# A change to a kernel

A Trainium2 kernel in raw Bass. Each change is traced through the code before it is run; then its result is given, and at the end why.

## The inputs

From the reference program:

~~~python
D_MODEL = 1024
BATCH = 1
SEQ = 512
DEPTH = 1
PLE_DIM = 256
EPS = 1e-6
RET_HEADS = 4
RET_QK_DIM = 256
RET_V_DIM = 512
RET_CHUNK = 128
RET_ROPE_BASE = 10000.0
DIL_GROUPS = ((128, 1), (512, 4), (2048, 16))
DIL_SLOTS = 8
DIL_HEAD_DIM = 64
DIL_BLOCK = 128
ROPE_THETA = 500000.0
ROPE_DIM = DIL_HEAD_DIM // 4
D_FF = 4 * D_MODEL
RET_QK_W = RET_HEADS * RET_QK_DIM
RET_V_W = RET_HEADS * RET_V_DIM
DIL_HEADS = len(DIL_GROUPS) * DIL_SLOTS
DIL_W = DIL_HEADS * DIL_HEAD_DIM
DIL_OUT_W = DIL_SLOTS * DIL_HEAD_DIM
SPLITS = (RET_QK_W, RET_QK_W, RET_V_W, RET_V_W, DIL_W, DIL_W, DIL_W, D_MODEL, D_MODEL)
IN_W = RET_QK_W * 2 + RET_V_W * 2 + DIL_W * 3 + D_MODEL * 2
DEPTH_2 = 2
GRID_W = 64
CTX_LEN = 256
N_MIXERS = 4
ROPE_BASE = 10000.0
NORM_EPS = 1e-6
NEG_INF = -1e30
Q_BLOCK = 128
NA_HEADS = 16
NA_HEAD_DIM = D_MODEL // NA_HEADS
NA_WIN_ROWS = 8
NA_WIN_COLS = 16
RW_HEAD = 64
RW_HEADS = D_MODEL // RW_HEAD
RW_DECAY_LORA = 64
RW_ICLR_LORA = 64
RW_GATE_LORA = 128
def setup_inputs(seed=0):
    out = dict(first_inputs(seed))
    for name, value in second_inputs(seed + 1).items():
        if name != "x":
            out[name + "_2"] = value
    return out
def setup_inputs(seed=0):
    import zlib
    import numpy as np
    out = dict(_drawn_inputs(seed))
    spreads = {}
    factors = {'b_gate': 8.0,
     'g_post_mix': 4.268,
     'g_pre_mlp': 4.537,
     'g_post_mlp': 5.379,
     'g_pre_ple': 8.0,
     'b_ple_gate': 8.0,
     'g_post_ple': 5.427,
     'norm1_g_2': 3.559,
     'norm2_g_2': 4.53,
     'ada_b_2': 5.082,
     'na_q_g_2': 8.0,
     'na_k_g_2': 8.0,
     'na_rpb_2': 8.0,
     'rw_w1_2': 8.0,
     'rw_w2_2': 8.0,
     'rw_a0_2': 3.246,
     'rw_a1_2': 3.929,
     'rw_a2_2': 3.831,
     'rw_k_k_2': 11.959,
     'rw_ln_g_2': 22.198,
     'rw_ln_b_2': 64.0}
    for name, (base, spread) in spreads.items():
        noise = np.random.default_rng([zlib.crc32(name.encode()), seed]).standard_normal(out[name].shape)
        drawn = base * np.exp(spread * noise) if base else spread * noise
        out[name] = jnp.asarray(drawn.astype(out[name].dtype))
    for name, factor in factors.items():
        out[name] = (out[name] * factor).astype(out[name].dtype)
    return out
~~~

## The kernel

This version passes the check below. Parts that the changes do not touch are left out, as marked.

~~~python
from contextlib import ExitStack
import numpy as np
import concourse.bass as bass
from concourse import mybir
F32 = mybir.dt.float32
BF16 = mybir.dt.bfloat16
I32 = mybir.dt.int32
U32 = mybir.dt.uint32
ALU = mybir.AluOpType
ACT = mybir.ActivationFunctionType
AX = mybir.AxisListType.X
P = 128
D = 1024
KD = D // P
SEQ = 512
LT = SEQ // P
CTX = 256
CT = CTX // P
NT = LT + CT
TOK = SEQ + CTX
W = 512
# ... lines 22 to 33 left out
STRIP = 32
# ... lines 35 to 44 left out
CAP_L, CAP_C = 2 * SEQ // EXPERTS, 2 * CTX // EXPERTS
SLOTS = CAP_L + CAP_C
D_EXP = 1024
ROUTES = 4
RW_PAIRS = 8
CH = 64
# ... lines 51 to 54 left out
RW_STAGES = 6
GN_EPS = 64e-5
RPB_PAD = 32
RING = 3
SLOT = KD * W
# ... lines 60 to 69 left out
def constants():
# ... lines 71 to 95 left out
    kk = np.arange(STRIP)[None, :]
    for n, j in enumerate((0, 1, 3)):
        qcol = 16 * j + cc
        lo = np.clip(qcol - 8, 0, GRID - 16) - np.clip(16 * j - 8, 0, GRID - STRIP)
# ... lines 100 to 102 left out
    rows = np.stack([f, f // CAP_L, f // CAP_C], 1)
# ... lines 104 to 127 left out
        self.number, self.bank, self.width = number, bank, width
        self.engine, self.count, self.before = engine, count, before
class JobPlan:
    def __init__(self):
        self.jobs, self.at, self.holder, self.taken = {}, 0, [None] * 8, {"act": 0, "dve": 0}
# ... lines 133 to 138 left out
        before = [self.holder[bank + i] for i in range(width) if self.holder[bank + i]]
# ... lines 140 to 147 left out
MINORS = ("p1", "p6", "p5", "p7", "p2", "p4", "p3")
LAST_MINORS = ("p1", "p6", "p7", "p2", "p4", "p5", "p3")
HK, HW = KD // 2, W // 2
UPS, DOWN_PARTS = D_FF // W, D_FF // D
# ... lines 152 to 180 left out
    plan = JobPlan()
# ... lines 182 to 353 left out
def plan_recurrence(plan, norm):
# ... lines 355 to 413 left out
    plan.add("act", "rw_ot", RW_PAIRS - 1, bank=4)
    for n in range(2):
        for t in range(LT):
            plan.add("dve", "rw_o", n, t, bank=((5, 6, 7, 1), (0, 2, 3, 4))[n][t])
# ... lines 418 to 428 left out
def plan_weights(a):
    def square(w, n):
        return [(w[:, n * W:(n + 1) * W].rearrange("(k p) n -> p k n", p=P), 0, KD, W)]
    loads = []
    w_in = a["w_in"]
    for i, (g, kind) in enumerate(DIL_STEPS):
        c0 = COL_DIL + kind * DIL_GROUPS * W + g * W
        loads.append(("dil_proj", square(w_in[:, c0:c0 + W], 0), ("dil_proj", i, DIL_STRIDE - 1)))
    def modulation(l):
        for n in range(ADA_JOBS[l]):
            w = a["ada_w"][l][:, n * ADA_COLS[l]:(n + 1) * ADA_COLS[l]].rearrange("(k p) n -> p k n", p=P)
            loads.append(("ada", [(w, 0, KD, ADA_COLS[l])], ("ada", l, n)))
    modulation(0)
    for h in range(RET_HEADS):
        q, k = (w_in[:, c + h * RET_QK:c + (h + 1) * RET_QK].rearrange("(k p) n -> p k n", p=P) for c in (COL_RQ, COL_RK))
        loads.append(("ret_qk", [(q, 0, KD, RET_QK), (k, KD * RET_QK, KD, RET_QK)], ("ret_qk", h, "p3")))
        loads.append(("ret_v", square(w_in[:, COL_RV:], h), ("ret_v", h, "p3")))
        loads.append(("ret_g", square(w_in[:, COL_RG:], h), ("ret_g", h, "p3")))
    for n in range(2):
        loads.append(("mix_gate", square(w_in[:, COL_GATE:], n), ("mix_gate", 0, n, "p3")))
        loads.append(("mix_gate", square(w_in[:, COL_GATE + D:], n), ("mix_gate", 1, n, "p3")))
    for n in range(2):
        for half in range(2):
            loads.append(("mix_ret", square(a["w_ret_out"][half * D:(half + 1) * D], n), ("mix_ret", n, "p3") if half else None))
    loads.append(("mix_dil", [(a["w_dil_out"].rearrange("(k p) n -> p k n", p=P), 0, 4, D)], ("mix_dil", KD - 1)))
    for n in range(2):
        loads.append(("mix_o", square(a["w_o"], n), ("mix_o", n, "p3")))
    for n in range(D_FF // W):
        loads.append(("up", square(a["w_up"], n), ("up", n, "p3")))
    for n in range(2):
        for part in range(4):
            loads.append(("down", square(a["w_down"][part * D:(part + 1) * D], n), ("down", n, "p3") if part == 3 else None))
    for n in range(2):
        loads.append(("ple_gate", square(a["w_ple_gate"], n), ("ple_gate", n, LT - 1)))
    loads.append(("ple_in", [(a["w_ple_in"].rearrange("(k p) n -> p k n", p=P), 0, 2, D)], ("ple_in", 1, LT - 1)))
    for n in range(4):
        loads.append(("na_proj", square(a["na_w_qkv"], n), ("na_proj", (n + 1) * NT - 1)))
    for n in range(2):
        loads.append(("na_v", square(a["na_w_qkv"][:, 2 * D:], n), ("na_v", n, NT - 1)))
    modulation(1)
    for n in range(2):
        w = a["na_w_o"][:, n * W:(n + 1) * W].rearrange("(k p) n -> p k n", p=P)
        halves = [(w[:, k:k + KD // 2, :], k * W, KD // 2, W) for k in (0, KD // 2)]
        loads.append(("na_o", halves, ("na_o", n, NT - 1)))
    for q in "rkv":
        for n in range(2):
            loads.append(("rw_proj", square(a[f"rw_w_{q}"], n), ("rw_proj", q, n, (LT if q == "r" else NT) - 1)))
    for q in "wa":
        pieces = [(a[f"rw_{q}1"].rearrange("(k p) r -> p k r", p=P), 0, KD, 2 * CH),
                  (a[f"rw_{q}2"].rearrange("r (o d) -> r o d", o=1), KD * 2 * CH, 1, D)]
        pieces += [(a[f"rw_{q}0"][z].partition_broadcast(P).rearrange("p (o d) -> p o d", o=1), KD * 2 * CH + (1 + z) * D, 1, D) for z in range(2)]
# ... lines 480 to 488 stand in the diff
                  ("norm_g", 4 * KD), ("na_q_g", 1), ("na_k_g", 1), ("rw_mix", 6 * KD), ("cond", 2 * KD)):
    COLUMNS[_name] = (sum(n for _, n in COLUMNS.values()), _n)
N_COLUMNS = sum(n for _, n in COLUMNS.values())
def build(nc, a, out, debug=None):
    plan = plan_jobs()
    loads = plan_weights(a)
    ctx = ExitStack()
    signals = {}
    def sem(name):
        if name not in signals:
            signals[name] = nc.alloc_semaphore(name)
        return signals[name]
    def sb(name, *shape, dt=F32):
        return ctx.enter_context(nc.sbuf_tensor(name, [P, *shape], dt))
    h = sb("h", NT, D)
    ring = sb("ring", RING, SLOT)
    ident = sb("ident", P)
    ring_flat = ring[:, :, :].rearrange("p a b -> p (a b)")
# ... lines 507 to 510 left out
    ARENA = 32768
    arena = sb("arena", ARENA)
    class Carve:
        def __init__(self, at=0):
            self.at = at
        def take(self, *shape, dt=F32):
            n = int(np.prod(shape))
            assert self.at + n <= ARENA, (self.at, n)
            v = arena[:, self.at:self.at + n]
            self.at += n
            if dt != F32:
                v = v.bitcast(dt)
            names = "abcd"[:len(shape)]
            if len(shape) > 1:
                v = v.rearrange(f"p ({' '.join(names)}) -> p {' '.join(names)}", **dict(zip(names[1:], shape[1:])))
            return v
    def col(name, k=0):
        at, _ = COLUMNS[name]
        return cols[:, at + k:at + k + 1]
    def bank(job):
        lo = job.bank % 2 * W
        return psum[job.bank // 2][:, lo:lo + job.width * W]
# ... lines 533 to 539 left out
    def taken(eng, *key):
        eng.wait_ge(freed[plan[key].engine], plan[key].count)
# ... lines 542 to 549 left out
    def piece(i):
        return ring_flat[:, i % PIECES * PIECE:(i % PIECES + 1) * PIECE]
# ... lines 552 to 622 left out
    xn_na, hT_na = n.take(NT, D), n.take(KD, TOK)
    mod_rows = [junk[:, W:W + P]]
    n = Carve()
    naq = n.take(KD, TOK)
    n.take(KD, TOK)
    na_oT = hT_na
    nak = n.take(KD, TOK)
# ... lines 630 to 634 left out
    first_na, first_na_o = ([name for name, _, _ in loads].index(x) for x in ("na_proj", "na_o"))
    spare = ring[:, first_na % RING, SLOT // 2:SLOT].rearrange("p (e a b) -> p e a b", e=2, a=4)
    na_bias = [spare[:, 0], spare[:, 1], n.take(4, 2 * P), junk[:, :].rearrange("p (a b) -> p a b", a=4)]
    na_sh = arena[:, na_at:na_at + 2 * NA_BUFFERS * W].rearrange("p (b e k) -> p b e k", b=NA_BUFFERS, e=2)
    na_share = ring[:, (first_na + 1) % RING, SLOT // 2:SLOT // 2 + NA_BUFFERS * P].rearrange("p (b q) -> p b q", b=NA_BUFFERS)
    na_rows = ring[0:2, (first_na + 1) % RING, SLOT - ADA_COLS[1]:SLOT]
    na_ph = ring[:, (first_na + 2) % RING, SLOT // 2:SLOT].rearrange("p (b e k) -> p b e k", b=NA_BUFFERS, e=2)
    ada_rows = [[junk[:, b * P:(b + 1) * P] for b in range(2)], [n.take(ADA_COLS[1])[0:2, :], na_rows]]
    na_mask = n.take(3, 2 * P)
    mod_rows.append(na_s[:, 0, 0:P])
# ... lines 645 to 647 left out
    def half_size(*shape):
        v = n.take(int(np.prod(shape)) // 2).bitcast(BF16)
        names = "abcd"[:len(shape)]
        return v.rearrange(f"p ({' '.join(names)}) -> p {' '.join(names)}", **dict(zip(names[1:], shape[1:])))
    n = Carve()
    xn_moe = n.take(NT, D)
    hT_moe = n.take(KD, TOK)
# ... lines 655 to 669 left out
    selT = n.take(2, TOK)
# ... lines 671 to 678 left out
    y_gate, y_gate_c = n.take(W), n.take(QW)
    n = Carve()
    hT_rw = n.take(KD, TOK)
    xx = n.take(KD, TOK)
    xs = [n.take(KD, TOK), n.take(KD, TOK)]
    xn_rw = xs[1].rearrange("p k t -> p (k t)").rearrange("p (t d) -> p t d", d=D)
# ... lines 685 to 693 stand in the diff
    c_sum, c_sum_ex, c_ind = n.take(2, P), n.take(2, P), n.take(2)
# ... lines 695 to 701 stand in the diff
    RT = [[x[:, TOK + b * SEQ:TOK + (b + 1) * SEQ] for x in xT] for b in range(2)]
    tkT, tgv = [n.take(NT, P) for _ in range(2)], n.take(RW_STEPS, P)
    rbT, rtT = ([n.take(LT, 2, CH) for _ in range(2)] for _ in range(2))
    w_end = [[n.take(RW_STEPS) for _ in range(2)] for _ in range(2)]
# ... lines 706 to 717 stand in the diff
    rw_s = sb("rw_s", 48)
    n = Carve(ARENA - 4 * SEQ - 2 * D - D)
    rw_gate, rw_ot = n.take(D), n.take(2, W)
    def zT(f):
        return zT_lo[:, f, :] if f < 4 else zT_hi[:, f - 4, :]
    mod_dram = nc.dram_tensor("mod_dram", [2, 2, 6 * D], F32).ap()
    spill = {q: nc.dram_tensor(f"spill_{q}", [RW_PAIRS, P, LT if q in "rg" else NT, P], F32).ap()
             for q in ("r", "g", "k", "v", "w0", "w1", "a0", "a1")}
    x_dram = nc.dram_tensor("moe_x_dram", [TOK, D], F32).ap()
    y_dram = nc.dram_tensor("moe_y_dram", [TOK, D], F32).ap()
# ... lines 728 to 735 left out
    USES = list(NORMS)
    tiles_before = {u: sum(NORMS[x] for x in USES[:i]) for i, u in enumerate(USES)}
# ... lines 738 to 740 left out
    def norm_place(use, t):
        return tiles_before[use] + (NORM_ORDER[use].index(t) if use in NORM_ORDER else t) + 1
    def h_ready(eng, use, t):
        i = USES.index(use)
# ... lines 745 to 755 left out
            eng.wait_ge(sem("rw_added"), LT + t + 1)
    def ada_parts(l):
        n = ADA_COLS[l] // ADA_WAYS
        return [(P // ADA_WAYS * j, slice(j * n, (j + 1) * n)) for j in range(ADA_WAYS)]
# ... lines 760 to 774 left out
    halved_loads = [i for i, (name, _, _) in enumerate(loads) if name in HALVED_NAMES]
    def weight_quarters(s):
        i = halved_loads[s]
        assert loads[i][0] == HALVED[s][0][0], s
        if loads[i][0] == "ret_qk":
# ... lines 780 to 785 left out
    def sums_of(name):
        return 4 * TOKEN_SUMS.index(name)
    def two(x):
        return x.rearrange("p (a b) -> p a b", a=2)
    def spilled_jobs():
        for q in "rkv":
            for n in range(2):
                for t in range(LT if q == "r" else NT):
                    yield q, n, t, ("rw_proj", q, n, t)
# ... lines 795 to 802 left out
    EARLY, LATE = ("k", "w0", "w1", "a0", "a1", "r"), ("v", "g")
    def early_landed(eng, p):
        eng.wait_ge(sem(f"rw_early_landed_{p % 2}"), 16 * (len(EARLY) + 1) * (p // 2 + 1))
    def late_landed(eng, p):
        eng.wait_ge(sem(f"rw_late_landed_{p % 2}"), 16 * (len(LATE) + 1) * (p // 2 + 1))
    low_slot = {q: [name for name, _, _ in loads].index(f"rw_low_{q}") % RING for q in "wa"}
    def halves(x, lv, z):
        return x.rearrange("p j h (a two b) -> p j h a two b", two=2, b=1 << lv)[:, :, :, :, z, :]
    def by_two(x):
        return x.rearrange("p h j s -> p h (j s)")
    KEPT = CH
# ... lines 814 to 820 stand in the diff
        sp.wait_ge(sem("const_landed"), 16 * 6)
        goes_on = 0
        def experts(l):
            n = n_pieces // 2
            full(sp, *(("na_o", 1, NT - 1) if l == 0 else ("rw_o", 1, LT - 1)))
            for i in range(l * n, (l + 1) * n):
                if i >= l * n + PIECES and i % GROUP == 0:
                    group_free(sp, (i - PIECES) // GROUP)
                sp.dma_start(piece(i), expert_piece(a, i)).then_inc(piece_landed[i % PIECES], 16)
                if i == PIECES - 1:
                    for t in range(NT):
                        sp.wait_ge(sem("normed"), tiles_before["moe0"] + t + 1)
                        sp.dma_start(x_dram[t * P:(t + 1) * P, :], xn_moe[:, t, :]).then_inc(sem("moe_x_stored"), 16)
        def load_rpb(f):
            sp.wait_ge(sem("strip_stored"), 16 * 48)
            if f >= 2:
                taken(sp, "na_score", (f - 1) * NT - 1)
            for hd in (2 * f, 2 * f + 1):
                for r in range(ROWS):
                    sp.dma_start(na_bias[hd % 4][16 * r:16 * r + 16, 0:3, :],
# ... lines 841 to 849 stand in the diff
                full(sp, "moe_y_c", 0, EXPERTS - 1)
            elif i >= RING:
                last = loads[i - RING][2]
                if last:
                    full(sp, *last)
# ... lines 855 to 866 stand in the diff
                        sp.wait_ge(sem("mod_stored"), 64 * ADA_JOBS[0] + 16 * ADA_JOBS[1])
                dst = ring[:, i % RING, at:at + k * n].rearrange("p (k n) -> p k n", n=n)
# ... lines 869 to 874 stand in the diff
            sp.dma_start(out[t * P:(t + 1) * P, :], h[:, t, :]).then_inc(sem("out_stored"), 16)
        sp.wait_ge(sem("out_stored"), 16 * LT)
    slot_count, landed_at = [0] * RING, []
    for i, (_, pieces, _) in enumerate(loads):
        slot_count[i % RING] += 16 * len(pieces)
        landed_at.append(slot_count[i % RING])
    @block.gpsimd
    def _(pool):
        def load(dst, name, signal):
            pool.dma_start(dst, a[name]).then_inc(sem(signal), 16)
# ... lines 885 to 898 left out
        def load_bias(l, n):
            rows = ada_rows[l][n % len(ada_rows[l])]
            src = a["ada_b"][l, n * ADA_COLS[l]:(n + 1) * ADA_COLS[l]]
            if l == 0:
                for lo, part in ada_parts(l):
                    pool.dma_start(rows[lo:lo + 2, :], src[part].partition_broadcast(2)).then_inc(sem(f"ada_0_bias_landed_{n % 2}"), 16)
            else:
                pool.dma_start(rows, src.partition_broadcast(2)).then_inc(sem(f"ada_1_bias_landed_{n % len(ada_rows[l])}"), 16)
# ... lines 907 to 950 left out
        pool.dma_start(gb_mix, a["g_post_mix"].partition_broadcast(P)).then_inc(sem("post_gain_landed"), 16)
        add_weights(first_o + 1)
        pool.wait_ge(sem("post_added"), LT)
        pool.dma_start(gb_mlp, a["g_post_mlp"].partition_broadcast(P)).then_inc(sem("post_gain_landed"), 16)
# ... lines 955 to 958 left out
        pool.dma_start(gb_ple, a["g_post_ple"].partition_broadcast(P)).then_inc(sem("post_gain_landed"), 16)
# ... lines 960 to 986 left out
        for s in range(2):
            pool.dma_start(na_gate[:, s, :], mod_dram[0, s, 2 * D:3 * D].partition_broadcast(P)).then_inc(sem("na_gate_landed"), 16)
        def experts(l):
# ... lines 990 to 1006 left out
            for s in range(2):
                pool.dma_start(moe_gate[:, s, :], mod_dram[l, s, 5 * D:6 * D].partition_broadcast(P)).then_inc(sem("moe_gate_landed"), 16)
            for n in range(2):
                pool.dma_start(y_gate[n * HALF:(n + 1) * HALF, :], mod_dram[l, 0, 5 * D + n * W:5 * D + (n + 1) * W].partition_broadcast(HALF)
                               ).then_inc(sem("moe_gate_landed"), 16)
            for n in range(QUARTERS):
                pool.dma_start(y_gate_c[n * CAP_C:(n + 1) * CAP_C, :], mod_dram[l, 1, 5 * D + n * QW:5 * D + (n + 1) * QW].partition_broadcast(CAP_C)
# ... lines 1014 to 1033 left out
        fetch_rows(0)
        fetch_rows(1)
        for e in range(EXPERTS - 1):
            if e + 2 < EXPERTS:
                fetch_rows(e + 2)
            add_rows(e)
# ... lines 1040 to 1048 stand in the diff
            else:
                taken(pool, *key)
            pairs = slice(n * W // P, (n + 1) * W // P)
            pool.dma_start(spill[q][pairs, :, t, :].rearrange("a p d -> p a d"),
                           staging[:, i % RW_STAGES, :].rearrange("p (a d) -> p a d", d=P)).then_inc(sem(f"spilled_{i % RW_STAGES}"), 16)
# ... lines 1054 to 1077 stand in the diff
                                  ).then_inc(sem("rw_last_x_set"), 1)
        G = nc.gpsimd
        pool_step = [0]
        def link(ins):
            pool_step[0] += 1
            ins.then_inc(sem("pool_step"), 1)
# ... lines 1084 to 1086 left out
        def factors(p):
            I, k_a = {q: v[p % 2] for q, v in RW_IN.items()}, rw_rows[:, p % 2, 1, :]
# ... lines 1089 to 1092 left out
            for z in range(2):
                az, B, T = I[f"a{z}"], bh[p % 2][z], th[p % 2][z]
                link(G.tensor_tensor(T, az, across(k_a, NT), ALU.mult))
                G.tensor_tensor(B, kk, az, ALU.mult)
# ... lines 1097 to 1099 left out
        def weigh_bonus(p):
            I, k_a, r_k = {q: v[p % 2] for q, v in RW_IN.items()}, rw_rows[:, p % 2, 1, :], rw_rows[:, p % 2, 2, :]
            w = yd[0]
            early_landed(pool, p)
            if p >= 1:
                pool.wait_ge(sem("rw_bonus_ready"), p)
            if p >= 2:
                pool.wait_ge(sem("rw_read_out"), p - 1)
            link(G.tensor_tensor(w, I["a0"][:, 0:LT], I["a1"][:, 0:LT], ALU.add))
# ... lines 1109 to 1117 left out
        for p in range(RW_PAIRS):
            weigh_bonus(p)
            if p + 2 < RW_PAIRS:
# ... lines 1121 to 1123 left out
                load_early(p + 2)
            if p + 1 < RW_PAIRS:
                factors(p + 1)
            if 1 <= p < RW_PAIRS - 1:
                pool.wait_ge(sem("rw_read_out"), p)
                load_late(p + 1)
        taken(pool, "rw_ot", RW_PAIRS - 1)
        pool.dma_start(rw_gate, mod_dram[1, 0, 2 * D:3 * D].partition_broadcast(P)).then_inc(sem("rw_gate_landed"), 16)
        experts(1)
    @block.scalar
    def _(act):
# ... lines 1135 to 1142 left out
            A(norm_of[use][0][:, t, :], h[:, t, :], ACT.Square, accum_out=stats[:, t:t + 1]).then_inc(sem("norm_squared"), 1)
        def norm_root(use, lo, hi):
            act.wait_ge(sem("norm_var"), norm_place(use, hi - 1))
            A(stats[:, 16 + lo:16 + hi], stats[:, 8 + lo:8 + hi], ACT.Sqrt).then_inc(sem("norm_std"), hi - lo)
# ... lines 1147 to 1151 left out
        def norm_turned(use):
            _, dst = norm_of[use]
# ... lines 1154 to 1166 left out
        def first_part(key, parts, before=None):
# ... lines 1168 to 1171 left out
        def post_root(use, t, at):
            act.wait_ge(sem("post_var"), POSTS.index(use) * LT + t + 1)
            A(stats[:, at + 4 + t:at + 5 + t], stats[:, at + t:at + 1 + t], ACT.Sqrt).then_inc(sem("post_std"), 1)
        def post_pairs(use, then, parts, before=None):
# ... lines 1176 to 1195 left out
        for i in range(len(DIL_STEPS) + 1):
            if i < len(DIL_STEPS):
                g, kind = DIL_STEPS[i]
                for c in range(DIL_STRIDE):
                    ps = full(act, "dil_proj", i, c)
                    if kind == 2:
                        dst = vR[:, c, g * W:(g + 1) * W]
                    else:
                        dst = dil_tmp[:, c, :]
# ... lines 1205 to 1207 left out
            if i >= 1 and DIL_STEPS[i - 1][1] < 2:
                g, kind = DIL_STEPS[i - 1]
                for c in range(DIL_STRIDE):
                    ps = full(act, "dil_turn", i - 1, c).rearrange("p (f l) -> p f l", f=4)
                    dst = (qT, kT)[kind][:, 4 * g:4 * g + 4, c * P:(c + 1) * P]
# ... lines 1213 to 1251 left out
        before = ("ret_g", RET_HEADS - 1)
        for n in range(2):
            for b, (dst, bias) in enumerate(((gate_r, "b_gate_r"), (gate_a, "b_gate_a"))):
# ... lines 1255 to 1257 left out
                for f in range(4 * n, 4 * n + 4):
                    A(dst[:, f, :], dst[:, f, :], ACT.Sigmoid, bias=col(bias, f)).then_inc(sem("mix_gated"), 1)
# ... lines 1260 to 1298 left out
        for i in range(NA_STEPS + 2):
# ... lines 1300 to 1307 left out
            if i >= 2:
# ... lines 1309 to 1311 left out
                dst, g = (naq, "na_q_g") if half < 2 else (nak, "na_k_g")
# ... lines 1313 to 1320 left out
        for n in range(2):
            if n == 1:
                act.wait_ge(sem("na_strips_landed"), 16 * 2 * BLOCKS * LT)
            for t in range(NT):
                ps = full(act, "na_v", n, t)
                dst = na_v[:, t, :] if t < LT else na_vc[:, t - LT, n * W:(n + 1) * W]
# ... lines 1327 to 1347 left out
        def experts(l):
# ... lines 1349 to 1361 left out
            def gather(e, half):
                b = e % 2
                ps = full(act, "moe_gather", l, e, half).rearrange("p (k s) -> p k s", k=4)
                for k in range(4):
                    for s in range(1 if l else 2):
                        lo, hi = (0, CAP_L) if s == 0 else (CAP_L, SLOTS)
# ... lines 1368 to 1407 left out
        for i, (q, n, t, key) in enumerate(spilled_jobs()):
# ... lines 1409 to 1411 left out
            dst = staging[:, i % RW_STAGES, :]
            if q[0] in "wa":
                taken(act, *key)
                A(dst, dst, ACT.Sigmoid).then_inc(sem("rw_squashed"), 1)
                continue
            if i >= RW_STAGES:
                act.wait_ge(sem(f"spilled_{i % RW_STAGES}"), 16 * (i // RW_STAGES))
# ... lines 1419 to 1510 left out
    def _(dve):
# ... lines 1512 to 1517 left out
        def norm_part(use, lo, hi):
            xn, _ = norm_of[use]
            dve.wait_ge(sem("norm_squared"), norm_place(use, hi - 1))
            V.tensor_scalar(stats[:, 8 + lo:8 + hi], stats[:, lo:hi], 1.0 / D, EPS, ALU.mult, ALU.add).then_inc(sem("norm_var"), hi - lo)
            dve.wait_ge(sem("norm_std"), norm_place(use, hi - 1))
# ... lines 1523 to 1525 left out
        def post_add(use, t, std):
            F, _ = post_of[use]
            dve.wait_ge(sem("post_std"), POSTS.index(use) * LT + t + 1)
# ... lines 1529 to 1548 left out
        def join(key, parts, corner, after=None):
# ... lines 1550 to 1570 left out
        def post_tile(use, n, t):
            F, gb = post_of[use]
            sl = slice(n * W, (n + 1) * W)
            dve.wait_ge(sem("post_squared"), (2 * POSTS.index(use) + n) * LT + t + 1)
# ... lines 1575 to 1580 left out
        def post_pairs(use, then, parts, after=None, late=None, between=None):
# ... lines 1582 to 1586 left out
            dve.wait_ge(sem("post_gain_landed"), 16 * (POSTS.index(use) + 1))
# ... lines 1588 to 1715 left out
        for hd in range(RET_HEADS):
# ... lines 1717 to 1719 left out
            for b, dst in enumerate((rqT, rkT)):
# ... lines 1721 to 1727 left out
                V.tensor_tensor(dst[:, 1, :], dst[:, 1, :], rot_b, ALU.add).then_inc(sem("ret_rotated"), 1)
# ... lines 1729 to 2077 left out
        def mix(i, q, k, hi):
            c = "rwkvag".index(q) * KD + k
            V.scalar_tensor_tensor(xs[i % 2][:, k, 0:hi], xx[:, k, 0:hi], col("rw_mix", c), hT_rw[:, k, 0:hi], ALU.mult, ALU.add
                                   ).then_inc(sem("rw_mixed"), 1)
# ... lines 2082 to 2086 left out
        order = "rkvwag"
# ... lines 2088 to 2102 left out
        for i, (q, n, t, key) in enumerate(spilled_jobs()):
            if q[0] in "wa":
                if i >= RW_STAGES:
                    dve.wait_ge(sem(f"spilled_{i % RW_STAGES}"), 16 * (i // RW_STAGES))
# ... lines 2107 to 2117 left out
        def unit_keys(p, part):
# ... lines 2119 to 2124 left out
            elif part == 3:
                V.tensor_reduce(rw_s[:, 0:12], heads(e_pos), AX, ALU.add).then_inc(sem("rw_kk_squared"), 1)
            else:
# ... lines 2128 to 2130 left out
                V.tensor_tensor(heads(kk), heads(kk), by_head(rw_s[:, 0:12], 12), ALU.mult).then_inc(sem("rw_keys_ready"), 1)
        def scale(p, kind, z):
            I, _ = pair(p)
# ... lines 2134 to 2144 left out
        def sum_bonus(p):
            dve.wait_ge(sem("rw_bonus_weighed"), p + 1)
            V.tensor_reduce(bonus[:, p % 2, :], heads(yd[0]), AX, ALU.add).then_inc(sem("rw_bonus_ready"), 1)
# ... lines 2148 to 2209 left out
        def read_out(p, part):
            I, (_, _, _, ln_g, ln_b) = pair(p)
            y, d = yd
            if part == 1:
# ... lines 2214 to 2217 left out
                dve.wait_ge(sem("rw_bonus_ready"), p + 1)
# ... lines 2219 to 2244 left out
        def beside_level(p, g, lv):
            if (g, lv) == (0, 5):
                sum_bonus(p)
            if (g, lv) in KEYS and p + 1 < RW_PAIRS:
                unit_keys(p + 1, KEYS.index((g, lv)) + 1)
            if (g, lv) in READ_OUT and p >= 1:
                read_out(p - 1, READ_OUT.index((g, lv)) + 1)
            if p + 1 < RW_PAIRS:
                for kind, z in SCALE.get((g, lv), ()):
                    scale(p + 1, kind, z)
        dve.wait_ge(sem("rw_const_landed"), 16 * 7)
# ... lines 2256 to 2260 left out
        for p in range(RW_PAIRS):
            for g in range(RW_GROUPS):
                group_start(p, g)
                for lv in range(1, RW_LEVELS):
                    beside = rw_step_beside(p, g, lv)
                    last = lv == RW_LEVELS - 1
                    for z in range(0 if last else 2):
                        ps = two_banks(full(dve, "rw_x", p, g, z, lv), W)[:, :, KEPT:KEPT + P]
                        ps = ps.rearrange("p c (a two b) -> p c a two b", two=2, b=1 << lv)[:, :, :, z, :]
                        mask = c_join[:, z, lv - 1:lv, :].to_broadcast([P, 2, CH]).rearrange("p c (a b) -> p c a b", b=1 << lv)
# ... lines 2271 to 2274 left out
                    for z in range(0 if last else 2):
                        ps = two_banks(full(dve, "rw_join", p, g, z, lv), W)[:, :, KEPT:KEPT + CH].rearrange("p h (j a b) -> p j h a b", j=RW_TILES, b=1 << lv)
# ... lines 2277 to 2279 left out
                        else:
                            taken(dve, "rw_join", p, g, z, lv - 1)
                        free(V.tensor_tensor(T, T, ps, ALU.subtract), "rw_join", p, g, z, lv)
# ... lines 2283 to 2292 left out
        for i in range(RW_STEPS - 4, RW_STEPS):
            scan(RW_PAIRS - 1, i)
        for part in range(1, 7):
            read_out(RW_PAIRS - 1, part)
        dve.wait_ge(sem("rw_gate_landed"), 16)
        for n in range(2):
            for t in range(LT):
                i = n * LT + t
                ps = full(dve, "rw_o", n, t)
                sl = slice(n * W, (n + 1) * W)
                if i >= 2:
                    dve.wait_ge(sem("rw_added"), i - 1)
                free(V.tensor_tensor(rw_ot[:, i % 2, :], ps, rw_gate[:, sl], ALU.mult), "rw_o", n, t)
                taken(dve, "rw_o", n, t)
                V.tensor_tensor(h[:, t, sl], h[:, t, sl], rw_ot[:, i % 2, :], ALU.add).then_inc(sem("rw_added"), 1)
                if n == 1:
                    norm_part("moe1", t, t + 1)
        experts(1)
    @block.tensor
    def _(pe):
        mm, turn = nc.tensor.matmul, nc.tensor.transpose
# ... lines 2314 to 2321 stand in the diff
            return ring[:, i % RING, 0:k * n].rearrange("p (k n) -> p k n", n=n)
        def open_(*key):
            for before in plan[key].before:
                pe.wait_ge(freed[before.engine], before.count)
            return bank(plan[key])
        def close(ins, *key):
            assert done["pe"] == plan[key].number, (key, done["pe"], plan[key].number)
            done["pe"] += 1
            ins.then_inc(filled, 1)
        def product(key, lhs, rhs, nk, ncol=W, first=True):
            ps = open_(*key)
            for k in range(nk):
                ins = mm(ps[:, 0:ncol], lhs(k), rhs(k), start=(k == 0 and first), stop=(k == nk - 1))
            return ins
        def norm(use):
            xn, _ = norm_of[use]
            for s, tiles in enumerate((range(LT), range(LT, NT))[:1 + (NORMS[use] == NT)]):
# ... lines 2339 to 2350 left out
        def ada(l, n):
            pe.wait_ge(sem("cond_ready"), 1)
            w = weights("ada", KD, ADA_COLS[l])
            ps = open_("ada", l, n)
            for k in range(KD):
                for lo, part in ada_parts(l):
                    ins = mm(ps[lo:lo + 2, part if l else slice(0, P)], cond[:, :, k], w[:, k, part], start=(k == 0), stop=(k == KD - 1))
# ... lines 2358 to 2365 left out
        for i in range(len(DIL_STEPS) + 1):
            if i < len(DIL_STEPS):
                w = weights("dil_proj")
                for c in range(DIL_STRIDE):
                    ins = product(("dil_proj", i, c), lambda k: turned("dil", k, uT[:, k, c::DIL_STRIDE]), lambda k: w[:, k, :], KD)
# ... lines 2371 to 2381 left out
        heads = [slice(e * HD, (e + 1) * HD) for e in range(2)]
# ... lines 2383 to 2502 left out
        for n in range(2):
            for q in range(DOWN_PARTS):
                pe.wait_ge(sem("ff_squared"), KD * (q + 1))
                t1, t2, t3, t4 = (quarter(vT, k, t) for k in range(2) for t in range(2))
                halved(("down", n), q, ffT[:, KD * q:KD * (q + 1), :], (t1, t2, t4), f"down{DOWN_PARTS * n + q}", False, third=t3,
                       order=LAST_MINORS if n == 1 and q == DOWN_PARTS - 1 else MINORS)
# ... lines 2509 to 2790 left out
        for i, q in enumerate("rkvwag"):
            x = xs[i % 2]
            if q in "rkv":
                for n in range(2):
                    w = weights("rw_proj")
                    if q == "r" and n == 0:
                        banks = [open_("rw_proj", q, n, t) for t in range(LT)]
                        for k in range(KD):
                            pe.wait_ge(sem("rw_mixed"), k + 1)
# ... lines 2800 to 2804 left out
                    for t in range(LT if q == "r" else NT):
                        def mixed(k):
                            if n + t == 0:
                                pe.wait_ge(sem("rw_mixed"), i * KD + k + 1)
# ... lines 2809 to 2813 left out
            pe.wait_ge(sem("rw_mixed"), (i + 1) * KD)
# ... lines 2815 to 2942 left out
        pe.wait_ge(sem("rw_const_landed"), 16 * 7)
        for job in rw_prologue():
            side(*job)
        for p in range(RW_PAIRS):
            late_landed(pe, p)
            taken(pe, "rw_side", p, "T", 1)
            for g in range(RW_GROUPS):
                products(p, g)
                for lv in range(1, RW_LEVELS):
                    beside = rw_step_beside(p, g, lv)
                    for z in range(2):
                        if lv == 1:
                            taken(pe, "rw_a", p, g, z)
                        else:
                            taken(pe, "rw_join", p, g, z, lv - 1)
# ... lines 2958 to 2972 left out
                    for z in range(2 if lv < RW_LEVELS - 1 else 0):
                        taken(pe, "rw_m", p, g, z, lv)
                        taken(pe, "rw_x", p, g, z, lv)
                        ps = two_banks(open_("rw_join", p, g, z, lv), W)
                        X = xl[z].rearrange("p c j s -> p (c j s)")
                        for n in range(RW_TILES):
                            for hd, c, rows, to in quadrants:
                                j = n if c == 0 else RW_TILES - 1 - n
                                lo, hi = (CH // 2 * j, P) if c == 0 else (0, P - CH // 2 * (1 - j))
                                at = KEPT - CH * c
                                ins = mm(ps[to, hd, at + lo:at + hi], invT[z][rows, j, c, :], X[rows, lo:hi], start=True, stop=True)
                        close(ins, "rw_join", p, g, z, lv)
# ... lines 2985 to 3003 left out
                        for hd, c, d, rows in quadrants:
                            ins = mm(ps[rows, c, (c + z) % 2, j, d], inv_rows[z][rows, hd, j, :], gv[rows, z, j, d], start=True, stop=True)
                close(ins, "rw_tgv", p, g)
                ps = two_banks(open_("rw_tk", p, g), 2 * P).rearrange("p c (z j s) -> p c z j s", z=2, j=RW_TILES)
                for z in range(2):
                    for j, t in group_tiles(g, z):
# ... lines 3010 to 3021 stand in the diff
                out_products(n, 0, 4)
        for t in range(LT):
            out_products(t, 4 if t < 3 else 0, KD - 1)
# ... lines 3025 to 3034 stand in the diff
    x = np.asarray(x).reshape(-1, P)
    return x.T
def kernel(**inputs):
    from concourse import bacc
    from concourse.bass_utils import run_bass_kernel_spmd
# ... lines 3040 to 3057 left out
    for k in ("na_w_qkv", "na_w_o", "rw_w_r", "rw_w_k", "rw_w_v", "rw_w0", "rw_a0", "rw_g1", "rw_g2", "rw_w_o"):
# ... lines 3059 to 3063 left out
    arrays["rw_rows"] = np.stack([i["rw_k_k_2"][0], i["rw_k_a_2"][0], i["rw_r_k_2"][0].reshape(D), i["rw_ln_g_2"][0], i["rw_ln_b_2"][0]])
    arrays = {f"in_{k}": np.ascontiguousarray(v) for k, v in arrays.items()}
    a = {k[3:]: nc.dram_tensor(k, v.shape, mybir.dt.from_np(v.dtype), kind="ExternalInput").ap() for k, v in arrays.items()}
# ... lines 3067 to 3070 left out
~~~

## The check

Each version is built for the chip and then run in the instruction-level simulator with its race detector on. The run must end, and the outputs must be finite and agree with the reference within bounds. A version can fail by a data race, a semaphore race, a deadlock, NaN or inf, wrong values, a read of memory that it has not written, or a refusal by the build. The simulator fills memory that was never written with NaN and refuses most reads of bytes that still belong to an earlier tile.

## Change 1, to the kernel above

~~~diff
--- before.py
+++ after.py
@@ -480,9 +480,6 @@
         loads.append((f"rw_low_{q}", pieces, ("rw_high", q, 1, 1, NT - 1)))
     loads.append(("rw_low_g", [(a["rw_g1"].rearrange("(k p) r -> p k r", p=P), 0, KD, P),
                                (a["rw_g2"].rearrange("r (o d) -> r o d", o=1), KD * P, 1, D)], ("rw_high", "g", 0, 1, LT - 1)))
-    for n in (1, 0):
-        w = a["rw_w_o"][:, n * W:(n + 1) * W].rearrange("(k p) n -> p k n", p=P)
-        loads.append(("rw_o", [(w[:, lo:hi, :], lo * W, hi - lo, W) for lo, hi in ((0, 6), (6, KD))], ("rw_o", n, LT - 1)))
     return loads
 COLUMNS = {}
 for _name, _n in (("g_pre_mix", KD), ("b_gate_r", KD), ("b_gate_a", KD), ("g_pre_mlp", KD), ("g_pre_ple", KD),
@@ -685,9 +682,9 @@
     lowT = n.take(TOK)
     staging = n.take(RW_STAGES, W)
     RW_IN, at = {}, 0
-    for q in ("r", "g", "k", "v", "w0", "w1", "a0", "a1"):
+    for q in ("g", "r", "k", "v", "w0", "w1", "a0", "a1"):
         nt = LT if q in "rg" else NT
-        RW_IN[q] = [ring_flat[:, b * 5632 + at:b * 5632 + at + nt * P].rearrange("p (t d) -> p t d", d=P) for b in range(2)]
+        RW_IN[q] = [ring_flat[:, b * 5632 + at:b * 5632 + at + nt * P].rearrange("p (t d) -> p t d", d=P) for b in (1, 0)]
         at += nt * P
     assert at == 5632
     n = Carve()
@@ -695,7 +692,10 @@
     c_mask, c_join, c_pairs = n.take(2, 2, CH), n.take(2, RW_LEVELS - 1, CH), n.take(3, CH)
     c_blocks = n.take(P)
     rw_rows = n.take(2, 5, P)
+    even = n.at
     kh, bh, th = ([[n.take(NT, P) for _ in range(2)] for _ in range(2)] for _ in range(3))
+    o_rows = [(arena[:, even + 4 * TOK * i:even + 4 * TOK * i + k * W].rearrange("p (k n) -> p k n", n=W), 3 * i, k) for i, k in ((0, 3), (1, 3), (2, 2))]
+    w_o0 = ring_flat[:, 6144:6144 + SLOT].rearrange("p (k n) -> p k n", n=W)
     xT = [n.take(2 * TOK + 2 * SEQ) for _ in range(2)]
     TT = [n.take(TOK) for _ in range(2)]
     KT, BT = ([x[:, lo:lo + TOK] for x in xT] for lo in (0, TOK + 2 * SEQ))
@@ -706,12 +706,12 @@
     state, u = [n.take(2, P) for _ in range(2)], n.take(P)
     last_x = [n.take(2, RW_TILES, CH) for _ in range(2)]
     zT_hi = n.take(4, SEQ)
-    e_neg, e_pos, kk = n.take(LT, P), n.take(NT, P), n.take(NT, P)
     bonus = n.take(2, 8)
     aT, gT, inv_rows = ([n.take(2, RW_TILES, CH) for _ in range(2)] for _ in range(3))
     inv, invT = ([n.take(RW_TILES, 2, CH) for _ in range(2)] for _ in range(2))
     xl = [n.take(2, RW_TILES, CH // 2) for _ in range(2)]
     gv = n.take(2, RW_TILES, P)
+    e_neg, e_pos, kk = n.take(LT, P), n.take(NT, P), n.take(NT, P)
     zT_lo = h[:, LT:NT, :].rearrange("p t (f c) -> p (t f) c", f=2)
     yz = [junk[:, z * SEQ:(z + 1) * SEQ].rearrange("p (t d) -> p t d", d=P) for z in range(2)]
     yd = [ring_flat[:, RING * SLOT - (z + 1) * SEQ:RING * SLOT - z * SEQ].rearrange("p (t d) -> p t d", d=P) for z in range(2)]
@@ -814,7 +814,7 @@
     def two_banks(ps, n):
         return ps.rearrange("p (x s) -> p x s", x=2)[:, :, 0:n]
     block = ctx.enter_context(nc.Block())
-    first_rw, first_rw_o = ([name for name, _, _ in loads].index(x) for x in ("rw_proj", "rw_o"))
+    first_rw = [name for name, _, _ in loads].index("rw_proj")
     @block.sync
     def _(sp):
         sp.dma_start(h[:, 0:LT, :], a["x"].rearrange("(t p) d -> p t d", p=P)).then_inc(sem("x_landed"), 16)
@@ -841,9 +841,7 @@
                                  rpb_strip[hd, :, :, (7 - r) * STRIP:(15 - r) * STRIP].rearrange("n c k -> c n k")
                                  ).then_inc(sem(f"na_bias_landed_{hd % 4}"), 16)
         first_ada_1 = first_na_o - ADA_JOBS[1]
-        order = list(range(first_rw_o)) + [first_rw_o + 1, first_rw_o]
-        for i in order:
-            pieces = loads[i][1]
+        for i, (_, pieces, _) in enumerate(loads):
             if i == first_rw:
                 experts(0)
             if first_rw <= i < first_rw + RING:
@@ -855,12 +853,7 @@
                 else:
                     goes_on += 1
                     sp.wait_ge(used, goes_on)
-            if i >= first_rw_o:
-                taken(sp, "rw_ot", RW_PAIRS - 2)
-                sp.wait_ge(sem("rw_bonus_ready"), RW_PAIRS)
             for src, at, k, n in pieces:
-                if i == first_rw_o and at:
-                    taken(sp, "rw_ot", RW_PAIRS - 1)
                 if first_na_o <= i < first_na_o + 2 and at:
                     taken(sp, *(("na_score", NA_UNITS - NT - 1) if i == first_na_o else ("na_out", NA_UNITS - 1)))
                     if i > first_na_o:
@@ -869,6 +862,11 @@
                 sp.dma_start(dst, src).then_inc(landed[i % RING], 16)
             if i >= first_ada_1 and (i - first_ada_1) % 3 == 0 and (i - first_ada_1) // 3 < NA_HEADS // 2:
                 load_rpb((i - first_ada_1) // 3)
+        taken(sp, "rw_ot", RW_PAIRS - 2)
+        w = [a["rw_w_o"][:, n * W:(n + 1) * W].rearrange("(k p) n -> p k n", p=P) for n in range(2)]
+        sp.dma_start(w_o0, w[0]).then_inc(sem("rw_o_landed"), 16)
+        for dst, k, n in o_rows:
+            sp.dma_start(dst, w[1][:, k:k + n, :]).then_inc(sem("rw_o_late_landed"), 16)
         experts(1)
         for t in range(LT):
             taken(sp, "moe_add", 1, EXPERTS - 1, "lat", t, 1)
@@ -1040,9 +1038,31 @@
         pool.wait_ge(sem("moe_rows_added"), 32 * (EXPERTS - 1))
         for t in range(NT):
             pool.dma_start(acc[:, t, :], y_dram[t * P:(t + 1) * P, :]).then_inc(sem(f"moe_sum_landed_{t}"), 16)
+        def load_pair(p, names, rows, signal):
+            for q in names:
+                pool.dma_start(RW_IN[q][p % 2], spill[q][p]
+                               ).then_inc(sem(f"{signal}_{p % 2}"), 16)
+            if rows:
+                pool.dma_start(rw_rows[:, p % 2, rows], a["rw_rows"][rows, p * P:(p + 1) * P].partition_broadcast(P)
+                               ).then_inc(sem(f"{signal}_{p % 2}"), 16)
+        def load_early(p):
+            load_pair(p, EARLY, slice(0, 3), "rw_early_landed")
+        def load_late(p):
+            load_pair(p, LATE, slice(3, 5), "rw_late_landed")
         squashed = 0
         uses = [0] * RW_STAGES
         for i, (q, n, t, key) in enumerate(spilled_jobs()):
+            if (q, n, t) == ("w0", 0, 0):
+                pool.wait_ge(sem("rw_mixed"), 6 * KD)
+                for dst, name in ((c_sum, "rw_sum"), (c_sum_ex, "rw_sum_ex"), (c_ind, "rw_ind"), (c_mask, "rw_mask"), (c_join, "rw_join"),
+                                  (c_pairs, "rw_pairs"), (c_blocks, "rw_blocks")):
+                    pool.dma_start(dst if len(dst.shape) == 2 else dst.rearrange("p a b -> p (a b)") if len(dst.shape) == 3 else
+                                   dst.rearrange("p a b c -> p (a b c)"), a[name]).then_inc(sem("rw_const_landed"), 16)
+            if (q, n, t) == ("g", 0, 0):
+                for b in range(RW_STAGES):
+                    pool.wait_ge(sem(f"spilled_{b}"), uses[b])
+                load_early(0)
+                load_pair(0, "v", None, "rw_late_landed")
             if q[0] in "wa":
                 squashed += 1
                 pool.wait_ge(sem("rw_squashed"), squashed)
@@ -1054,24 +1074,9 @@
             uses[i % RW_STAGES] += 16
         for i in range(RW_STAGES):
             pool.wait_ge(sem(f"spilled_{i}"), uses[i])
-        taken(pool, "rw_low", "g")
-        for dst, name in ((c_sum, "rw_sum"), (c_sum_ex, "rw_sum_ex"), (c_ind, "rw_ind"), (c_mask, "rw_mask"), (c_join, "rw_join"),
-                          (c_pairs, "rw_pairs"), (c_blocks, "rw_blocks")):
-            pool.dma_start(dst if len(dst.shape) == 2 else dst.rearrange("p a b -> p (a b)") if len(dst.shape) == 3 else
-                           dst.rearrange("p a b c -> p (a b c)"), a[name]).then_inc(sem("rw_const_landed"), 16)
-        def load_pair(p, names, rows, signal):
-            for q in names:
-                pool.dma_start(RW_IN[q][p % 2], spill[q][p]
-                               ).then_inc(sem(f"{signal}_{p % 2}"), 16)
-            pool.dma_start(rw_rows[:, p % 2, rows], a["rw_rows"][rows, p * P:(p + 1) * P].partition_broadcast(P)
-                           ).then_inc(sem(f"{signal}_{p % 2}"), 16)
-        def load_early(p):
-            load_pair(p, EARLY, slice(0, 3), "rw_early_landed")
-        def load_late(p):
-            load_pair(p, LATE, slice(3, 5), "rw_late_landed")
-        for p in range(2):
-            load_early(p)
-            load_late(p)
+        load_pair(0, "g", slice(3, 5), "rw_late_landed")
+        load_early(1)
+        load_late(1)
         pool.wait_ge(sem("rw_const_landed"), 16 * 7)
         for z in range(2):
             nc.gpsimd.tensor_copy(last_x[z].rearrange("p c j s -> p (c j) s"), c_pairs[:, 2:3, :].to_broadcast([P, 2 * RW_TILES, CH])
@@ -2314,8 +2319,6 @@
         load_no = [0]
         def weights(name, k=KD, n=W):
             i = load_no[0]
-            if name == "rw_o":
-                i = 2 * first_rw_o + 1 - i
             assert loads[i][0] == name, (loads[i][0], name)
             pe.wait_ge(landed[i % RING], landed_at[i])
             load_no[0] += 1
@@ -3010,12 +3013,12 @@
                         for hd, c, d, rows in quadrants:
                             ins = mm(ps[d, c, z, j, :], kh[p % 2][z][rows, t, d], inv_rows[z][rows, hd, j, :], start=True, stop=True)
                 close(ins, "rw_tk", p, g)
-        w = weights("rw_o")
+        pe.wait_ge(sem("rw_o_landed"), 16)
         taken(pe, "rw_ot", RW_PAIRS - 2)
         def out_products(t, lo, hi):
             ps = open_("rw_o", 0, t) if lo == 0 else bank(plan["rw_o", 0, t])
             for k in range(lo, hi):
-                mm(ps, zT(k)[:, t * P:(t + 1) * P], w[:, k, :], start=(k == 0), stop=False)
+                mm(ps, zT(k)[:, t * P:(t + 1) * P], w_o0[:, k, :], start=(k == 0), stop=False)
         for n in range(4):
             scan(RW_PAIRS - 1, RW_STEPS - 4 + n)
             if n < 3:
@@ -3025,10 +3028,11 @@
         read_out(RW_PAIRS - 1)
         taken(pe, "rw_ot", RW_PAIRS - 1)
         for t in range(LT):
-            close(mm(bank(plan["rw_o", 0, t]), zT(KD - 1)[:, t * P:(t + 1) * P], w[:, KD - 1, :], start=False, stop=True), "rw_o", 0, t)
-        w = weights("rw_o")
+            close(mm(bank(plan["rw_o", 0, t]), zT(KD - 1)[:, t * P:(t + 1) * P], w_o0[:, KD - 1, :], start=False, stop=True), "rw_o", 0, t)
+        pe.wait_ge(sem("rw_o_late_landed"), 16 * len(o_rows))
+        rows = [dst[:, k, :] for dst, _, n in o_rows for k in range(n)]
         for t in range(LT):
-            ins = product(("rw_o", 1, t), lambda k: zT(k)[:, t * P:(t + 1) * P], lambda k: w[:, k, :], KD)
+            ins = product(("rw_o", 1, t), lambda k: zT(k)[:, t * P:(t + 1) * P], lambda k: rows[k], KD)
             close(ins, "rw_o", 1, t)
         experts(1)
 def columns_of(x):
~~~

### Trace

**Step 1. Hunks in order.**
- `plan_weights`: both `rw_o` loads are dropped.
- `RW_IN`: `g` now precedes `r`, and pair parity maps to ring half `(1, 0)`.
- `e_neg, e_pos, kk` move behind `gv`.
- SP loses the `first_rw_o` ordering and waits. It gains five transfers on `rw_o_landed` and `rw_o_late_landed`.
- Pool loads constants at job `("w0", 0, 0)`, most of pair 0 at `("g", 0, 0)`, and the rest afterwards. `taken(pool, "rw_low", "g")` goes.
- PE's `weights` loses its index swap, and the `rw_o` products read the new views.

**Step 2. Ring layout.** The ring has 3 × 4096 = 12288 columns. A pair takes 512+512+6·768 = 5632. Even pairs hold 5632..11264 and odd pairs 0..5632; `yd` holds 11264..12288. In the even half, `g` is 5632..6144, `r` 6144..6656, `k` to 7424, `v` to 8192, `w0` to 8960, `w1` to 9728 and `a0` to 10496. `w_o0` is 6144..10240. It covers pair 6 data and misses pair 7 and `yd`.

Can pair 6 still be read when `w_o0` lands? SP first does `taken(sp, "rw_ot", RW_PAIRS - 2)`. That job follows `read_out(6)`, which waits for `rw_bonus_ready` of 7, hence for `weigh_bonus(6)`. The scans of pair 6 precede its read-out. The dropped `rw_bonus_ready` wait guarded pair 7's columns, which are no longer overwritten.

**Step 3. Early pair 0 load against live weights.** Loads other than modulation number 68 through `rw_low_g`, taking nine `dil_proj`. With 12 jobs of 512 columns and 24 of 256, the last is index 103, slot 1, 4096..6144: 1024 columns of `rw_g1` and 1024 of `rw_g2`. The job counts are inferred, as `ADA_COLS` is left out. Before `("g", 0, 0)` the early loads touch 6144..11264 and skip `g`.

Are `rw_low_w` in slot 2 and the old projection in slot 1's upper half finished with? `pool.wait_ge(sem(f"spilled_{b}"), uses[b])` covers every r, k, v, w and a job issued so far, taking `g` as last in the left-out generator. Their matmuls and bias reads are therefore complete, and so are the DRAM spills read back. Pair 0's `g` and all of pair 1 wait for every spill, including the last `g` job.

**Step 4. Counts.** `late_landed(0)` needs 16·3 = 48. `"v"` gives 16 with `rows=None`; `"g"` and rows 3..5 give 32. `early_landed(0)` needs 112: six tensors and one row transfer. `slice(0, 3)` is truthy. `rw_o_landed` receives 16 and `rw_o_late_landed` 48, both awaited in full. These close.

**Step 5. Constants and deadlock.** `rw_mixed` at 6·8 = 48 means that every `mix` read of `hT_rw` (0..6144) is over. Constants and `rw_rows` end at 514+256+640+192+128+1280 = 3010, with `RW_LEVELS` 6 since `1 << 5` is half of 64. So `even` = 3010.

Can the wait at w0 hang? Mix `g` needs `xs[1]`, held by the low product of w. That needs v's evacuation at most, whose spills precede w0 on Pool. The printed DVE loop over `spilled_jobs()` also follows the section with `order`. No cycle appears in the printed lines.

**Step 6. Earlier starts.** `rw_const_landed` no longer implies that all spills are done. `staging` is 25344..28416. The new `e_neg, e_pos, kk` start near 30594, so early `unit_keys(0)` stays clear. `aT, gT, inv_rows` now fall near 27266..28802, over `staging`. Their producer follows PE's `late_landed(pe, p)`, which includes `g` and so all spills. DVE lines 2256 to 2260 are left out; whether they write `state` (near 24050, over `xs[1]` and `lowT`) cannot be decided here. The carve total is unchanged by the reordering.

**Step 7. `rw_gate` and `rw_ot`.** They lie at 27648..29696, now over `aT` to `invT`. The gate DMA follows `taken(pool, "rw_ot", RW_PAIRS - 1)`, after pair 7's last scan. That ordering suffices.

**Step 8. `o_rows` when written.** Each `kh`, `bh`, `th` buffer is 768 columns, four per name, 3072 = `4 * TOK`. The views are 3010..4546, 6082..7618 and 9154..10178: the even-parity `kh[0]`, `bh[0]` and most of `th[0]`. Pair 7 uses index 1, and no pair 8 is prepared. After `rw_ot` of pair 6 these bytes are idle, so the write itself is safe.

**Step 9. `o_rows` until their last read.** PE reads all eight rows for each `("rw_o", 1, t)`, t = 0..3. What else writes these arena columns meanwhile? `xn_moe` is the first take of its carve, 0..6144, tile t at 1024·t. DVE, inside the n = 1 loop, calls `norm_part("moe1", t, t + 1)` straight after adding tile t. That waits for `norm_squared`, raised by ACT's `A(norm_of[use][0][:, t, :], h[:, t, :], ACT.Square, ...)`. ACT's release is `rw_added` at `LT + t + 1`.

At t = 0 the square goes to 0..1024, dead constants. At t = 1 it goes to 1024..2048, dead constants and `rw_rows`. At t = 2 `rw_added` reaches 7 and the square goes to 2048..3072. `o_rows[0]` begins at 3010, so 62 columns of row k = 0 are overwritten.

Has PE finished `("rw_o", 1, 3)` by then? Banks for n = 1 are 0, 2, 3 and 4; job 3 has its own bank. Of PE's work, DVE's add of tile 2 waits only for `full(dve, "rw_o", 1, 2)`. DVE cannot even start tile 3 before the tile 2 square, since `norm_part` blocks on it. No printed wait puts that square after job 3's matmuls. The Trainium skill's architecture overview says that engines run in parallel and synchronize only through semaphores, so this pair is unordered. In the previous code these weights were in the ring, away from `xn_moe`.

The table `norm_of` is left out, so `xn_moe` as the `moe1` destination is an inference: it is the mixture-of-experts carve's only printed normalized buffer.

**Step 10. Remaining end state.** `experts(1)` on SP waits for `full(sp, "rw_o", 1, LT - 1)` before using the ring, so `w_o0` is safe. `hT_moe` at 6144.. is filled from PE transposes issued after the `rw_o` products, so `o_rows[1]` and `o_rows[2]` are safe on that route.

**Step 11. Weighing.** Loads, counts and early starts hold up where printed. The strongest fault is the 62-column overlap between tile 2's normalization write and PE's read for tile 3. Values might survive by timing, but the race detector should flag the unordered accesses. The main doubt is the unseen `norm_of`; the unseen DVE lines in step 6 would give the same letter. The forecast is a data race.

Verdict before the run: it fails with a data race (chance of passing: 30 in 100).

### Result

The version failed with a data race.

~~~text
RaceCondition: Single-core race (core 0)
WRITE(arena) without proper synchronization with prior op READ(arena) which is PE instruction #19825, but this WRITE is only synchronized with PE instructions through #19824.
Prior Instruction I-41328 :  PE Matmult wait:S[psum_freed_act]>=1108 out=[dt.float32@bank2_set:[[1024, 128], [1, 512]]] in=[dt.float32@arena_set+3010:[[32768, 128], [1, 512]], dt.float32@h_set+4480:[[6144, 128], [1, 128]]] start_tensor_calc=True stop_tensor_calc=False tile_size=(128, 128) tile_position=(0, 0) 
Current Instruction I-6983 : ACT Activation wait:S[rw_added]>=7 out=[dt.float32@arena_set+2048:[[32768, 128], [1, 1024]], dt.float32@stats_set+2:[[64, 128], [1, 1]]] in=[dt.float32@h_set+2048:[[6144, 128], [1, 1024]], 0, 1, 0] func=ActivationFunctionType.Square  update:S[norm_squared]++1
~~~

## Trying a fix

Step 9 found it. I-41328 is the row 0 product of `("rw_o", 1, 3)`, PE instruction #19825, reading arena 3010. I-6983 is tile 2's square, writing 2048..3072 at `rw_added` 7. Every row has to start at 3072 or above.

~~~diff
--- before.py
+++ after.py
@@ -695,5 +695,6 @@
     even = n.at
     kh, bh, th = ([[n.take(NT, P) for _ in range(2)] for _ in range(2)] for _ in range(3))
-    o_rows = [(arena[:, even + 4 * TOK * i:even + 4 * TOK * i + k * W].rearrange("p (k n) -> p k n", n=W), 3 * i, k) for i, k in ((0, 3), (1, 3), (2, 2))]
+    o_rows = [(arena[:, at:at + k * W].rearrange("p (k n) -> p k n", n=W), lo, k)
+              for at, lo, k in ((even + W, 0, 2), (even + 4 * TOK, 2, 3), (even + 8 * TOK, 5, 3))]
     w_o0 = ring_flat[:, 6144:6144 + SLOT].rearrange("p (k n) -> p k n", n=W)
     xT = [n.take(2 * TOK + 2 * SEQ) for _ in range(2)]
~~~

The rows move to 3522..4546, 6082..7618 and 9154..10690, all inside idle even-parity buffers, and cover k = 0..7 in order. Tile 3's write to 3072..4096 follows the last product. Three transfers keep the count at 48. The added columns 10178..10690 end where `th[1]` begins. A left-out writer or a later hidden race is the remaining risk, judged smaller than the evidence for the cure. Chance of passing: 85 in 100.

The patched version passed the check.

The run confirms the cure in the simulator; the patched version was not run on a chip. The patch adds no wait and gives up no overlap or part of the change. "Every row has to start at 3072 or above" is too strong: a ring place, or a wait before the square, would also do. The clean run shows no left-out writer racing with the new rows. All eight rows change place, and rows 2 and 5 also change buffer; a version that moves row 0 alone was not run.

## Why change 1 failed

The deciding rule comes from the message and the Trainium skill's overview: engines run in parallel, and unsynchronized access to the same memory is a real hazard. A semaphore that proves one tile's product finished does not cover the next tile's reads. Before the change, a ring slot kept these weights apart from `xn_moe`. A chip is exposed: if tile 3's product is late, it can read what tile 2's normalization wrote in place of 62 columns of row 0's weights.

The trace in hindsight. Step 9 decided it, with the right pair of instructions, tile, 62 columns and missing order. Its inference about the unseen `norm_of` is confirmed by the write at 2048.

Step 1 is false: "gains five transfers" should be four, one for `w_o0` and three for `o_rows`. Step 6 is false: "over `xs[1]` and `lowT`". With its own start of 24050, `state` takes 512 columns and ends at 24562, inside `xs[1]`, which ends at 24576.

Step 10 covers `hT_moe` only; columns 6082 to 6143 of `o_rows[1]` lie in tile 5 of `xn_moe`, which the printed `rw_o` loop does not normalize.

Steps 3, 5 and 6 leaned on inferred counts. The message's 3010 confirms `even`; the patched version keeps the early loads and passes, so step 6's doubt raises no fault in the simulator.

To carry over. When weights move from a ring slot into dead columns of a shared arena, lay every later view of those columns over them, and check that each new write is ordered after the last matmul that reads the columns it overwrites, not just after the matmul of its own tile.
